# A change to a kernel

A Trainium2 kernel in raw Bass. Each change is traced through the code before it is run; then its result is given, and at the end why.

## The inputs

From the reference program:

~~~python
D_MODEL = 1024
BATCH = 1
SEQ = 256
DEPTH = 2
N_EVEN = (DEPTH + 1) // 2
N_ODD = DEPTH // 2
N_Q_HEADS = 8
N_KV_HEADS = 2
HEAD_DIM = 64
Q_GROUP = N_Q_HEADS // N_KV_HEADS
WINDOW = 128
ATTN_BLOCK = 128
ALIBI_MAX = 8.0
CONV_WIDTH_B = D_MODEL // 2
CONV_GROUPS_B = 8
CONV_K_B = 3
Q_DIM = N_Q_HEADS * HEAD_DIM
KV_DIM = N_KV_HEADS * HEAD_DIM
EVEN_IN = Q_DIM + 2 * KV_DIM + 3 * CONV_WIDTH_B
EVEN_MIX = Q_DIM + CONV_WIDTH_B
EVEN_SPLITS = (Q_DIM, Q_DIM + KV_DIM, Q_DIM + 2 * KV_DIM, Q_DIM + 2 * KV_DIM + CONV_WIDTH_B, Q_DIM + 2 * KV_DIM + 2 * CONV_WIDTH_B)
LRU_WIDTH = D_MODEL
LRU_HEADS = 8
LRU_HEAD_DIM = LRU_WIDTH // LRU_HEADS
CONV_K_C = 4
LRU_C = 8.0
D_FF = (D_MODEL * 7) // 2
N_EXPERTS = 8
TOP_K = 2
MOE_BLOCK = 128
NORM_EPS = 1e-6
NEG_INF = -1e30
ROPE_THETA = 10000.0
Q_BLOCK = 128
BIG = 1e9
NSA_HEADS = 8
NSA_KV_GROUPS = 2
NSA_HEADS_PER_GROUP = NSA_HEADS // NSA_KV_GROUPS
CMP_BLOCK = 32
CMP_STRIDE = 16
CMP_HIDDEN = 256
SLC_BLOCK = 64
SLC_TOPK = 16
def setup_inputs(seed=0):
    out = dict(first_inputs(seed))
    for name, value in second_inputs(seed + 1).items():
        if name != "x":
            out[name + "_2"] = value
    return out
def setup_inputs(seed=0):
    import zlib
    import numpy as np
    out = dict(_drawn_inputs(seed))
    spreads = {}
    factors = {'hy_q_gain': 6.118,
     'hy_k_gain': 2.854,
     'rg_gate_a_b': 50.456,
     'rg_gate_x_b': 28.748,
     'cmp_pos_k_2': 32.298,
     'cmp_pos_v_2': 3.238,
     'diff_lk1_2': 5.555,
     'diff_lk2_2': 8.0,
     'sgu_norm_2': 7.964,
     'b_merge_2': 8.0,
     'hy_sinks': 8.0,
     'diff_subln_2': 2.954}
    for name, (base, spread) in spreads.items():
        noise = np.random.default_rng([zlib.crc32(name.encode()), seed]).standard_normal(out[name].shape)
        drawn = base * np.exp(spread * noise) if base else spread * noise
        out[name] = __import__('jax').numpy.asarray(drawn.astype(out[name].dtype))
    for name, factor in factors.items():
        out[name] = (out[name] * factor).astype(out[name].dtype)
    return out
~~~

## The kernel

This version passes the check below. Parts that the changes do not touch are left out, as marked.

~~~python
import numpy as np
import math
from collections import deque
from contextlib import ExitStack
from dataclasses import dataclass
from itertools import product
import concourse.bass as bass
from concourse import mybir
from concourse.alu_op_type import AluOpType as ALU
F32 = mybir.dt.float32
F32R = mybir.dt.float32r
I32 = mybir.dt.int32
# ... lines 13 to 15 left out
DFF, DFF2, NE = 3584, 2816, 8
EPS = 1e-6
NEG = -1e30
C_ID, C_MASK, C_D, C_IOTA, C_UT, C_ONES = 0, 128, 384, 640, 768, 896
# ... lines 20 to 26 stand in the diff
        self.sem, self.n = (on.sem, on.total) if on else (sem, 0)
        self.value = {k: self.n + i + 1 for i, k in enumerate(keys)}
        self.total = self.n + len(self.value)
    def of(self, *key):
        return self.sem, self.value[key]
    def by(self, *key):
        self.n += self.step
        assert self.value[key] == self.n, (self.sem, key, self.n)
        return self.sem, self.step
# ... lines 36 to 38 left out
    def of(self, *key):
        return self.whole.of(self.kind, *key)
    def by(self, *key):
        return self.whole.by(self.kind, *key)
class Steps:
    def __init__(self, sem):
        self.sem, self.n = sem, 0
    def by(self):
        self.n += 1
        return self.sem, 1
    def of(self):
        return self.sem, self.n
# ... lines 51 to 67 left out
    def start(self, g):
        self.side.append(g)
# ... lines 70 to 76 left out
def skip(n):
    for _ in range(n):
        yield False
# ... lines 80 to 96 left out
def program(nc, A, out):
    with ExitStack() as ctx:
        def sem(name):
            return ctx.enter_context(nc.semaphore(name))
        def signal(name, *keys, on=None):
            return Signal(None if on else sem(name), list(product(*keys)), on)
        top = [16512]
        def at(name, shape, dt, off=None):
            if off is None:
                off = top[0]
                n = 4
                for k in shape[1:]:
                    n *= k
                top[0] += (n + 31) // 32 * 32
            return nc.alloc_sbuf_tensor_at(name, shape, dt, offset=off)
# ... lines 112 to 119 left out
        XHI = at("XHI", [128, 8, 256], F32R)
        XLO = at("XLO", [128, 8, 256], F32R)
        XNO = top[0]
        XN = at("XN", [128, 2, 1024], F32)
# ... lines 124 to 166 left out
        rW = at("rW", [128, 2, 8, 128], F32, XNO)
        mHI = at("mHI", [128, 28, 128], F32R, base)
# ... lines 169 to 179 stand in the diff
        vY = at("vY", [128, 1024], F32, base)
        vG = at("vG", [128, 2, 128], F32, base + 26624)
# ... lines 182 to 221 left out
        B = [ctx.enter_context(nc.psum_tensor(f"B{i}", [128, 512], F32)) for i in range(8)]
# ... lines 223 to 237 left out
        LG, L2, T1, T2, E1, E2, T8, MK, GT, P1 = (small(16) for _ in range(10))
        m1, m2, i1, i2, ex, g1, g2, den = (small(2) for _ in range(8))
        cm, RG, R2, LOW = small(1), small(8), small(1), small(8)
# ... lines 241 to 249 left out
        def cst(c, n):
            return CST[:, c:c + n]
# ... lines 252 to 255 left out
        def R(t):
            return t.bitcast(F32)
# ... lines 258 to 261 left out
        def tile(t):
            return slice(t * 128, t * 128 + 128)
        def half(h):
            return slice(h * 512, h * 512 + 512)
# ... lines 266 to 399 left out
        lin = sem("lin")
        def use(j):
            return lin, used[j]
        def fin(name, t, b=0):
            return lin, fins[(name, t, b)]
        fill = [sem(f"w{i}") for i in range(NRAW + NX)]
        hi, lo = signal("hi", range(NP)), signal("lo", range(NP))
        T, H = range(2), range(2)
        norms = [0, 1, 2, 3, 4, 8, 9, 13, 14]
        x_in = [sem("x0"), sem("x1")]
        id_in, par_in, cst_in, pos_in, rout_in, rw_in = (sem("in_" + k) for k in ("id", "par", "cst", "pos", "rout", "rw"))
        gain_in = [sem("g0"), sem("g1")]
        mix_in = {k: sem("in_" + k) for k in ("w2k", "w2v", "gwt", "gn")}
        out_ok = [sem("out0"), sem("out1")]
# ... lines 414 to 417 left out
        xn, xt, xhi = (signal(k, norms, T, H) for k in ("xn", "xt", "xhi"))
        xlo = signal("xlo", norms, T, H)
        xadd = signal("xadd", [1, 2, 3, 8, 9, 13, 14], T, H)
        dve = Steps(sem("dve_steps"))
# ... lines 422 to 432 left out
        silu, hm, htr, hhi, hlo = (Signal(sem(k), fkeys) for k in ("silu", "hm", "htr", "hhi", "hlo"))
# ... lines 434 to 442 left out
        EX = range(NE)
        route, rt8, mk = signal("route", T, on=hs), signal("rt8", T, on=hsq), signal("mk", T, on=hnm)
# ... lines 445 to 454 stand in the diff
        in_pe, in_dve = [], []
        for x in EX:
            in_pe += [("pick", x, 0), ("pick", x, 1), ("slot", x)]
# ... lines 458 to 463 left out
        second_pe, second_dve = Signal(sem("second_pe"), in_pe), Signal(sem("second_dve"), in_dve)
        vpick, vslot, vused, vtr, vcm = (View(second_pe, k) for k in ("pick", "slot", "used", "tr", "cm"))
        vg, vx, vr, vhm, vh, vy, vadd = (View(second_dve, k) for k in ("g", "x", "r", "hm", "h", "y", "add"))
        vsl = signal("vsl", EX, range(7))
# ... lines 468 to 471 left out
        glo_ = signal("glo", LL, T, on=hz)
# ... lines 473 to 533 left out
        nev = Signal(sem("nev"), parts)
# ... lines 535 to 550 left out
        ntt = Signal(sem("ntt"), parts)
        npv = Signal(sem("npv"), parts)
# ... lines 553 to 576 left out
        def mbank(e, cb, b):
            return (14 * e + 2 * cb + b) % 4
# ... lines 579 to 581 left out
        def gate_pair(n, part, c):
            return 8 + n * 4 + part * 2 + c
        LAM0 = [0.8 - 0.6 * math.exp(-0.3 * l) for l in range(L)]
# ... lines 585 to 590 stand in the diff
            return 50 + m
        def RE(m):
            return 59 + m
# ... lines 594 to 603 left out
        def sync(e):
            def pieces_to(n):
                for j in range(fed[0], n):
# ... lines 607 to 609 left out
                    elif i >= NRAW:
# ... lines 611 to 613 left out
            def gains(s):
                e.dma_start(G[:, s % 2, :], bc(rows[s], [128, 1024])).then_inc(gain_in[s % 2], 16)
# ... lines 616 to 622 left out
            e.dma_start(CST[:, 0:128], A["cst"][:, 0:128]).then_inc(id_in, 16)
# ... lines 624 to 628 left out
            e.dma_start(CST[:, 128:C_N], A["cst"][:, 128:C_N]).then_inc(cst_in, 16)
            e.dma_start(POSI[:, :], A["pos"]).then_inc(pos_in, 16)
            pieces_to(9)
            gains(1)
            pieces_to(15)
            e.wait_ge(*xn.of(0, 1, 1))
            gains(2)
# ... lines 636 to 639 left out
            e.wait_ge(*xn.of(1, 1, 1))
            gains(3)
            pieces_to(PL["rx0"][0] + 15)
            e.wait_ge(*xn.of(2, 1, 1))
            gains(4)
# ... lines 645 to 652 stand in the diff
            with e.If(over > 128):
                n = 0
                for x in EX:
                    srcs = [A[k][x, cb, p] for cb in range(7) for k in ("m_g", "m_u") for p in range(4)]
                    srcs += [A["m_d"][x, h, p] for h in range(2) for p in range(14)]
                    for src in srcs:
# ... lines 659 to 662 left out
                        e.dma_start(vW[:, n % 2, :], src).then_inc(v_in[n % 2], 16)
                        n += 1
            for l in LL:
                s0, p = 5 + 5 * l, PL[l]
                if l == 0:
# ... lines 668 to 673 stand in the diff
                for n, k in enumerate("cab"):
                    pieces_to(p["m" + k][1][3] + 14)
                    e.wait_ge(*gz.of(l, n, 1, 1))
                    gains(s0 + 2 + n)
# ... lines 678 to 681 left out
                if s0 + 5 < len(rows):
                    pieces_to(p["f"][0][0][0] + 15)
                    e.wait_ge(*xn.of(s0 + 3, 1, 1))
                    gains(s0 + 5)
            pieces_to(NP)
            for t in T:
                e.wait_ge(*xn.of(14, t, 1))
                e.dma_start(out[tile(t), :], XN[:, t, :]).then_inc(out_ok[t], 16)
# ... lines 690 to 748 left out
        def tensor(e):
            clock = Clock()
            free, met = [None] * 8, {}
            def emptied(b, by):
                if free[b]:
                    e.wait_ge(*free[b])
                free[b] = by
# ... lines 756 to 763 left out
            def linear(name, lhs, known, bank, by, on=None):
                for w in groups[name]:
                    wh, wl = halves(w, w.n)
                    xh, xl = lhs(w.kt, w.t)
                    b = bank(w.t, w.b)
                    fresh(w, known(w.kt, w.t))
                    if w.start:
                        emptied(b, by(w.t, w.b))
                    e.matmul(B[b][:, 0:w.n], lhsT=xh, rhs=wh, start=w.start, stop=False)
                    e.matmul(B[b][:, 0:w.n], lhsT=xh, rhs=wl, start=False, stop=False)
                    i = e.matmul(B[b][:, 0:w.n], lhsT=xl, rhs=wh, start=False, stop=w.fin)
                    if w.done:
                        i.then_inc(lin, 1)
                    if w.fin and on:
                        on(w.t, w.b)
                    clock.tick()
# ... lines 780 to 792 left out
            def transposes(b, srcs, at=0):
                for i, s in enumerate(srcs):
                    r = e.transpose(B[b][:, tile(at + i)], s, ID)
                return r
# ... lines 797 to 801 left out
            def turn(s, t, h):
                e.wait_ge(*xn.of(s, t, h))
                emptied(6 + h, xlo.of(s, t, h))
                transposes(6 + h, [XN[:, t, tile(h * 4 + i)] for i in range(4)]).then_inc(*xt.by(s, t, h))
# ... lines 806 to 889 left out
            def recur():
# ... lines 891 to 896 left out
                linear("ro", tiles(rOHI, rOLO), lambda kt, t: rlo.of(kt), lambda t, h: t * 2 + h,
                       lambda t, h: xadd.of(3, t, h), on=lambda t, h: clock.start(turn_job(3, 0)) if (t, h) == (0, 1) else None)
            def m_route(t):
# ... lines 900 to 902 left out
                for kt in range(8):
                    if kt % 4 == 0:
                        e.wait_ge(*xlo.of(3, t, kt // 4))
                    e.matmul(B[t][:, 0:16], lhsT=XHI[:, kt, tile(t)], rhs=RWS[:, kt, :], start=(kt == 0), stop=False,
                             skip_group_check=True)
                    i = e.matmul(B[t][:, 0:8], lhsT=XLO[:, kt, tile(t)], rhs=RWS[:, kt, 0:8], start=False,
                                 stop=(kt == 7), skip_group_check=True)
                i.then_inc(*route.by(t))
            def m_sums(t):
                emptied(2 + t, p1.of(t))
                e.wait_ge(*mk.of(t))
                if t:
                    e.matmul(B[3][:, 0:8], lhsT=cst(C_ONES, 128), rhs=MK[:, 0:8], start=True, stop=False)
                e.matmul(B[2 + t][:, 0:8], lhsT=cst(C_UT, 128), rhs=MK[:, t * 8:t * 8 + 8], start=(t == 0),
                         stop=True).then_inc(*psum.by(t))
# ... lines 918 to 924 stand in the diff
            def m_slots(x):
# ... lines 926 to 944 stand in the diff
                e.wait_ge(*mhm.of(x, cb))
# ... lines 946 to 958 stand in the diff
                n = 0
                for x in EX:
                    e.wait_ge(*vg.of(x))
                    for h in H:
                        if h:
# ... lines 964 to 971 stand in the diff
                    for t in T:
                        r = e.matmul(B[7][:, 256:257], lhsT=vG[:, t, :], rhs=GT[:, t * 8 + x:t * 8 + x + 1],
                                     start=(t == 0), stop=(t == 1))
                    r.then_inc(*vslot.by(x))
                    for cb in range(7):
                        if cb:
                            e.wait_ge(*vhm.of(x, cb - 1))
                        for j in range(2):
                            for p in range(4):
                                e.wait_ge(v_in[n % 2], 16 * (n // 2 + 1))
                                for kk in range(2):
                                    r = e.matmul(B[j][:, :], lhsT=vX[:, p * 2 + kk, :], rhs=vW[:, n % 2, half(kk)],
# ... lines 984 to 1005 left out
            def experts():
# ... lines 1007 to 1013 left out
                emptied(4, glo.of(0, 0))
                emptied(5, glo.of(0, 1))
                for h in H:
                    m_pick(0, 4 + h, h, 0)
                    m_pick(0, 4 + h, h, 1)
                emptied(6, cnt.of(0))
                for t in T:
                    r = e.matmul(B[6][:, 0:8], lhsT=cst(C_ONES, 128), rhs=MK[:, t * 8:t * 8 + 8], start=(t == 0),
                                 stop=(t == 1))
                r.then_inc(*cnt_mm.by(0))
                def first_slots():
                    yield from skip(8)
                    m_slots(0)
                clock.start(first_slots())
# ... lines 1028 to 1041 stand in the diff
                        if h == 0:
                            clock.start(m_combine(x, 0))
                    if x == 3:
# ... lines 1045 to 1051 left out
                for _ in m_combine(NE - 1, 1):
                    pass
# ... lines 1054 to 1259 left out
        def vector(e):
# ... lines 1261 to 1276 left out
            def scale(s, t):
# ... lines 1278 to 1300 left out
            def add_to(t, h, b):
                return e.tensor_tensor(X[:, t, half(h)], X[:, t, half(h)], B[b][:, :], ALU.add)
# ... lines 1303 to 1325 left out
            def h_unit(u):
# ... lines 1327 to 1339 left out
                e.tensor_tensor(hSK[:, c], par(P_SINK + 2 * j, 2), hMX[:, c], ALU.subtract).then_inc(*hnm.by(u))
# ... lines 1341 to 1349 left out
                e.tensor_tensor(hOLO[:, j, tile(t)], B[7][:, 0:128], R(hOHI[:, j, tile(t)]), ALU.subtract).then_inc(*hol.by(u))
# ... lines 1351 to 1360 left out
            def h_gate(m):
                yield from skip(3)
                e.wait_ge(*chi.of(m))
                e.tensor_tensor(hOLO[:, 4 + m, :], hCV[:, m, :], R(hOHI[:, 4 + m, :]), ALU.subtract).then_inc(*clo.by(m))
            def hy():
# ... lines 1366 to 1381 left out
                for h in range(8):
                    e.tensor_scalar(hB[:, h, :], cst(C_D, 256), 2.0 ** -(h + 1), None, ALU.mult).then_inc(*hb.by(h))
# ... lines 1384 to 1388 left out
                def on(i, _):
                    b = i % 4
                    e.wait_ge(*fin("hw", i))
# ... lines 1392 to 1403 left out
            def f_hidden(f, HI, LO, HS, cb, t, n):
                v = slice(cb * 4, cb * 4 + n // 128)
                e.wait_ge(*silu.of(f, cb, t))
                e.wait_ge(*fin((f, cb), t, 1))
# ... lines 1408 to 1411 left out
                e.tensor_tensor(LO[:, v, tile(t)], blk128(B[6 + t][:, 0:n]), R(HI[:, v, tile(t)]),
                                ALU.subtract).then_inc(*hlo.by(f, cb, t))
# ... lines 1414 to 1422 left out
            def tables():
                e.wait_ge(*rwh.of(0))
                e.tensor_tensor(RWS[:, :, 8:16], RWF, R(RWS[:, :, 0:8]), ALU.subtract).then_inc(*rws.by(1))
# ... lines 1426 to 1468 left out
            def r_channel(m):
# ... lines 1470 to 1487 left out
                e.tensor_tensor(rOLO[:, m, :], rY[:, m, :], R(rOHI[:, m, :]), ALU.subtract).then_inc(*rlo.by(m))
            def recur():
                run("rx0")
                e.wait_ge(*fin("rx0", 0))
# ... lines 1492 to 1514 left out
            def m_rank(t):
                e.wait_ge(*psum.of(t))
                e8 = slice(t * 8, t * 8 + 8)
                e.scalar_tensor_tensor(P1[:, e8], B[2 + t][:, 0:8], 1.0, MK[:, e8], ALU.add, ALU.mult).then_inc(*p1.by(t))
            def m_onehot(x, t):
                if x == 0:
# ... lines 1521 to 1527 stand in the diff
                e.tensor_tensor(XLO[:, quad(h), tile(x % 2)], blk128(B[b][:, :]), R(XHI[:, quad(h), tile(x % 2)]),
                                ALU.subtract).then_inc(*glo.by(x, h))
            def m_gates():
# ... lines 1531 to 1538 left out
                after(e.tensor_tensor(g2, g1, ex, ALU.mult))
                e.tensor_tensor(v3(GT), v3(E2), b3(g2), ALU.mult)
                after(e.tensor_tensor(v3(T8), v3(E1), b3(g1), ALU.mult))
                e.tensor_tensor(GT, GT, T8, ALU.add).then_inc(*gt.by(0))
# ... lines 1543 to 1557 stand in the diff
                e.wait_ge(*msl.of(x, cb))
                e.wait_ge(*fin((x, cb, "u"), 0))
                e.tensor_tensor(mS[:, cb % 2, :], mS[:, cb % 2, :], B[mbank(x, cb, 1)][:, :], ALU.mult).then_inc(*mhm.by(x, cb))
                yield from skip(4)
# ... lines 1562 to 1567 stand in the diff
                    if (x, h, t) == (0, 0, 0):
                        e.wait_ge(*xadd.of(3, 1, 1))
                    add_to(t, h, b).then_inc(*madd.by(x, h, t))
                    yield from skip(1)
            def m_second():
                n = 0
                for x in EX:
                    if x == 0:
                        e.wait_ge(*use(PL["m"][4][1][1][13]))
                    for t in T:
                        r = e.tensor_scalar(vG[:, t, :], cst(C_IOTA, 128), 128.0, P1[:, t * 8 + x:t * 8 + x + 1],
# ... lines 1579 to 1599 left out
                    for t in T:
                        for h in H:
                            e.wait_ge(*vcm.of(x, t, h))
                            add_to(t, h, 7).then_inc(*vadd.by(x, t, h))
            def experts():
# ... lines 1605 to 1614 left out
                m_onehot(0, 0)
                m_top(1, 1)
                m_rank(1)
                m_onehot(0, 1)
                e.wait_ge(*late.of(1))
                e.tensor_tensor(ex, m2, m1, ALU.subtract).then_inc(*gexd.by(0))
                m_split(0, 0, 4)
                m_split(0, 1, 5)
                rests(PL["m"][0][0][0][0][0] + 7)
                m_gates()
                def first_slots():
                    yield from skip(9)
                    m_weight(0)
                clock.start(first_slots())
# ... lines 1629 to 1639 stand in the diff
                            clock.start(m_combine(x, 0))
                    if x == 3:
                        e.wait_ge(*cnt.of(0))
                        over = e.value_load(CNTI[0:1, 0:1], min_val=0, max_val=S)
                    if x == 4:
                        clock.rest()
# ... lines 1646 to 1655 stand in the diff
                    spread(4, t)
                for t in T:
                    for h in H:
                        split(4, t, h)
            def g_job(l):
# ... lines 1661 to 1669 left out
                for t in T:
# ... lines 1671 to 1677 left out
                    e.tensor_tensor(aOLO[:, 8:12, tile(t)], blk128(B[7][:, :]), R(aOHI[:, 8:12, tile(t)]),
                                    ALU.subtract).then_inc(*glo_.by(l, t))
# ... lines 1680 to 1686 left out
            def q_job(l, t):
# ... lines 1688 to 1702 left out
                for g in range(2):
                    s, d = upper(g)[1], aQ[t][:, g * 4:g * 4 + 4, :]
                    e.wait_ge(*qhi.of(l, t, g))
                    e.tensor_tensor(d[s], blk128(B[6 + g][:, :])[s], R(d[s]), ALU.subtract).then_inc(*qlo.by(l, t, g))
                    yield False
            def k_job(l, t):
# ... lines 1709 to 1721 left out
                src = B[6][:, :].rearrange("p (b g c) -> p g b c", g=2, c=128)
# ... lines 1723 to 1726 left out
            def c_job(l):
# ... lines 1728 to 1731 left out
                for kv in range(2):
# ... lines 1733 to 1740 left out
                    e.tensor_tensor(cXS[:, kv, :, 30:60], cX[:, kv], R(cXS[:, kv, :, 0:30]), ALU.subtract).then_inc(*cxl.by(l, kv))
# ... lines 1742 to 1748 left out
            def cmp_job(l):
# ... lines 1750 to 1758 left out
                e.tensor_tensor(aVB[:, :, :], bc(B[7][:, 0:64].unsqueeze(1), [128, 8, 64]),
                                bc(cst(C_IND, 8).unsqueeze(2), [128, 8, 64]), ALU.mult).then_inc(*cvb.by(l))
# ... lines 1761 to 1765 left out
                for t in T:
# ... lines 1767 to 1774 left out
                    e.tensor_tensor(p3, p3, b8(mx), ALU.subtract).then_inc(*pcx.by(l, t))
# ... lines 1776 to 1783 left out
                    if t == 0:
                        e.wait_ge(*cle.of(l))
                        e.scalar_tensor_tensor(nlam, pr[:, 3:4], -LAM0[l], pr[:, 2:3], ALU.add, ALU.subtract).then_inc(*cnl.by(l))
                    yield from skip(5)
            def n_unit(l, u):
# ... lines 1789 to 1816 left out
                e.tensor_tensor(aOLO[:, j, tile(t)], B[7][:, 0:128], R(aOHI[:, j, tile(t)]), ALU.subtract).then_inc(*nlo.by(l, u))
            def d_unit(l, u):
# ... lines 1819 to 1835 left out
                if h == 3:
# ... lines 1837 to 1849 left out
                    e.tensor_tensor(aOLO[:, 4:8, tile(t)], blk128(dT[:, :]), R(aOHI[:, 4:8, tile(t)]),
                                    ALU.subtract).then_inc(*dlo.by(l, t))
            def x_job(l, c, t):
                yield from skip(5)
                e.wait_ge(*xmh.of(l, c, t))
                e.scalar_tensor_tensor(XLO[:, quad(c), tile(t)], blk128(B[6 + c][:, :]), 0.5, R(XHI[:, quad(c), tile(t)]),
                                       ALU.mult, ALU.subtract).then_inc(*xml.by(l, c, t))
# ... lines 1857 to 1901 left out
        def scalar(e):
            clock, made = Clock(), [0]
            def casts(n):
                for j in range(made[0], n):
                    c = plan[j][1]
                    if j >= NHI:
                        e.wait_ge(*use(j - NHI))
                    e.wait_ge(fill[slots[j][0]], 16 * slots[j][1])
                    e.copy(WHI[:, j % NHI, 0:c], raw(j, c)).then_inc(*hi.by(j))
# ... lines 1911 to 1922 left out
            def round_x(s, t, h):
                e.wait_ge(*xt.of(s, t, h))
                e.copy(XHI[:, quad(h), tile(t)], blk128(B[6 + h][:, :])).then_inc(*xhi.by(s, t, h))
            def square_job(s, t, h):
                yield from skip(1)
                e.wait_ge(*xadd.of(s, t, h))
# ... lines 1929 to 1940 left out
            def h_prep(t):
                e.wait_ge(*fin("hkv", t))
# ... lines 1943 to 1948 left out
                e.activation(hKT[:, :, tile(t)], blk128(B[7][:, 0:256]), ACT.Copy, scale=par(P_KG)).then_inc(*hk_ok.by(t))
                e.wait_ge(*hqt.of(t))
                e.wait_ge(*hqg.of(0))
                e.activation(hQT[:, :, tile(t)], blk128(B[6][:, :]), ACT.Copy, scale=QG).then_inc(*hq_ok.by(t))
# ... lines 1953 to 1975 left out
            def hy():
# ... lines 1977 to 1989 left out
                def q(t, _):
                    e.wait_ge(*fin("hq", t))
# ... lines 1992 to 1997 left out
                def on(i, _):
                    if i >= 8:
                        clock.start(h_gate(i - 8))
                    elif i % 2 == 0:
                        m = i // 2
                        e.wait_ge(*fin("hw", i))
# ... lines 2004 to 2012 left out
            def ffn(f, s, ncols, HI, HS):
                for cb, n in enumerate(ncols):
                    def on(t, b):
# ... lines 2016 to 2018 left out
                        e.wait_ge(*fin((f, cb), t, 0))
# ... lines 2020 to 2026 left out
            def tables():
# ... lines 2028 to 2032 left out
                e.activation(sh, ang, ACT.Sin, scale=0.5).then_inc(*tab_act.by("sh"))
                yield from skip(6)
                e.wait_ge(*tab.of("al"))
                e.activation(su, al, ACT.Exp, scale=-0.0625).then_inc(*tab_act.by("u"))
            def r_turn(t):
                e.wait_ge(*fin("rx0", t))
# ... lines 2039 to 2042 left out
            def r_channel(m):
# ... lines 2044 to 2051 left out
                e.activation(rM[:, m, :], rR[:, m, :], ACT.Tanh, scale=SP4[:, m:m + 1]).then_inc(*rth.by(m))
# ... lines 2053 to 2056 left out
                e.activation(rR[:, m, :], rR[:, m, :], ACT.Exp, scale=SP8[:, m:m + 1]).then_inc(*rex.by(m))
# ... lines 2058 to 2066 left out
            def recur():
# ... lines 2068 to 2070 left out
                def x_out(i, _):
                    e.wait_ge(*fin("rx", i))
                    e.copy(rX[:, 4 + i, 3:259], B[i][:, 0:256]).then_inc(*rxb.by(4 + i))
                def y_out(m, _):
                    e.wait_ge(*fin("ry", m))
# ... lines 2076 to 2082 left out
            def m_round(x, h, b):
                e.wait_ge(*pick.of(x, h))
                e.copy(XHI[:, quad(h), tile(x % 2)], blk128(B[b][:, :])).then_inc(*ghi.by(x, h))
            def m_slots(x):
                e.wait_ge(*mtt.of(x))
# ... lines 2088 to 2099 stand in the diff
                e.wait_ge(*mtr.of(x, cb))
                if cb == 0 and x:
                    e.wait_ge(*fin((x - 1, "d", 1), 0))
                e.copy(mHI[:, quad(cb), :], blk128(B[4][:, :])).then_inc(*mhi.by(x, cb))
            def m_scaled(x, h):
                e.wait_ge(*rg.of(x))
# ... lines 2106 to 2112 stand in the diff
                    for cb in range(7):
                        e.wait_ge(*vused.of(n + 3))
                        if cb:
# ... lines 2116 to 2119 left out
            def experts():
# ... lines 2121 to 2127 left out
                m_round(0, 0, 4)
                m_round(0, 1, 5)
                e.wait_ge(*gexd.of(0))
                e.activation(ex, ex, ACT.Exp).then_inc(*gex.by(0))
                def first_slots():
                    yield from skip(8)
                    m_slots(0)
                clock.start(first_slots())
                def silu_out(x, cb):
                    def on(t, b):
                        e.wait_ge(*fin((x, cb, "g"), 0))
                        if cb >= 2 or x:
                            e.wait_ge(*mtr.of(x if cb >= 2 else x - 1, cb - 2 if cb >= 2 else cb + 5))
# ... lines 2141 to 2151 stand in the diff
                        e.wait_ge(*cnt.of(0))
                        over = e.value_load(CNTI[0:1, 0:1], min_val=0, max_val=S)
                    if x == 4:
# ... lines 2155 to 2159 left out
                for h in H:
                    for t in T:
                        e.wait_ge(*madd.of(7, h, t))
# ... lines 2163 to 2206 left out
            def cmp_job(l):
                yield from skip(124)
                for kv in range(2):
                    e.wait_ge(*fin((l, "rot"), 0, 3 + kv))
# ... lines 2211 to 2226 left out
                e.activation(GS, GA, ACT.Exp, scale=-1.0).then_inc(*cge.by(l))
# ... lines 2228 to 2285 left out
            def x_job(l, c, t):
                yield from skip(4)
                e.wait_ge(*xmt.of(l, c, t))
                e.activation(XHI[:, quad(c), tile(t)], blk128(B[6 + c][:, :]), ACT.Copy, scale=0.5).then_inc(*xmh.by(l, c, t))
            def mixer(l):
# ... lines 2291 to 2294 left out
                def uv_out(t, b):
                    e.wait_ge(*fin((l, "uv"), t, b))
                    e.activation((gU, gV)[b][:, t, :], B[pair(b, t)][:, :], ACT.Gelu_apprx_tanh).then_inc(*(gu, gv)[b].by(l, t))
                def q_out(t, _):
                    e.wait_ge(*fin((l, "q"), t))
                    e.copy(sQ[:, t, :], B[pair(2, t)][:, :]).then_inc(*qraw.by(l, t))
                def kv_out(t, _):
                    e.wait_ge(*fin((l, "kv"), t))
# ... lines 2303 to 2305 left out
                def cm_out(t, _):
                    e.wait_ge(*fin((l, "cm"), t))
# ... lines 2308 to 2312 left out
                def rot_out(t, b):
                    if b >= 3:
                        return
                    e.wait_ge(*fin((l, "rot"), t, b))
                    src = B[pair(5 + b, t)][:, :]
                    if b == 2:
                        e.copy(bV[:, t, :], src).then_inc(*vbc.by(l, t))
                        return
                    e.wait_ge(*(brp.of(l, 0, t) if b else ctt.of(l, t)))
                    e.copy(sQ[:, t, :], src).then_inc(*braw.by(l, b, t))
# ... lines 2323 to 2327 left out
                for n, k in enumerate("cab"):
                    Z = aZ if n else aMX
                    for c in range(2):
                        def gate(t, _):
                            e.wait_ge(*gz.of(l, n, c, t))
                            e.activation(Z[:, t, half(c)], Z[:, t, half(c)], ACT.Tanh, scale=0.5).then_inc(*gs.by(l, n, c, t))
# ... lines 2334 to 2345 left out
        with nc.Block() as blk:
            @blk.sync
            def _(e):
                sync(e)
            @blk.tensor
            def _(e):
                tensor(e)
            @blk.vector
            def _(e):
                vector(e)
            @blk.scalar
            def _(e):
                scalar(e)
            @blk.gpsimd
            def _(e):
# ... lines 2361 to 2371 left out
def _constants():
# ... lines 2373 to 2391 left out
    half = np.arange(32, dtype=np.float32)
# ... lines 2393 to 2481 left out
~~~

## The check

Each version is built for the chip and then run in the instruction-level simulator with its race detector on. The run must end, and the outputs must be finite and agree with the reference within bounds. A version can fail by a data race, a semaphore race, a deadlock, NaN or inf, wrong values, a read of memory that it has not written, or a refusal by the build. The simulator fills memory that was never written with NaN and refuses most reads of bytes that still belong to an earlier tile. The race detector takes semaphore waits and drains, with what follows from them, as order. Queue order serves between TensorE's matmuls and transposes, except in the row-tile case below; on another engine it does not order a compute instruction's write after an earlier compute instruction's read, whatever the distance. It also counts as data races, when nothing orders them, two engines on one PSUM bank and 32-partition quadrant, reads included; two matmuls from different row tiles of one tiling mode into one bank and quadrant; and two Pool instructions in which different Q7 cores both read or both write the same 16 partitions, the cores being counted from each operand's start partition. A wait on an engine's compute instruction covers its earlier compute instructions. Most reads of SBUF or PSUM bytes last written under another tensor's name are refused, padding included.

## Change 1, to the kernel above

~~~diff
--- before.py
+++ after.py
@@ -20,7 +20,7 @@
 C_CMA, C_CMM, C_IND, C_IO8, C_INVF, C_TU, C_I2, C_N = 1024, 1056, 1088, 1096, 1104, 1136, 1264, 1294
 P_QG, P_KG, P_HCW, P_RCW, P_RCB, P_GAB, P_GXB, P_LAM = 0, 1, 2, 14, 46, 54, 62, 70
 P_SUB, P_SGB, P_POS, P_SINK, P_LQ, P_N = 78, 80, 88, 152, 160, 168
-NRAW, NX, NHI = 13, 8, 9
+NRAW, NX, NHI = 13, 6, 9
 class Signal:
     def __init__(self, sem, keys, on=None):
         self.step = 1
@@ -169,11 +169,15 @@
         mLO = at("mLO", [128, 28, 128], F32R, base + 14336)
         o = base + 28672
         mS = at("mS", [128, 2, 512], F32, o)
-        mY = at("mY", [128, 512], F32, o + 4096)
-        mG = at("mG", [128, 2, 2, 128], F32, o + 6144)
-        mT = at("mT", [128, 2, 256], F32, o + 8192)
+        mYH = at("mYH", [128, 512], F32R, o + 4096)
+        mYL = at("mYL", [128, 512], F32R, XNO + 12288)
+        mG = at("mG", [128, 2, 2, 128], F32R, o + 6144)
+        mT = at("mT", [128, 2, 256], F32R, o + 8192)
         XRAW, XRAWR = pieces("XRAW", NX, o + 10240)
-        assert o + 10240 + NX * 4096 <= 229344
+        o += 10240 + NX * 4096
+        XNH = at("XNH", [128, 2, 1024], F32R, o)
+        XNL = at("XNL", [128, 2, 1024], F32R, XNO)
+        assert o + 8192 <= 229344
         vX = at("vX", [128, 8, 128], F32, base)
         vH = at("vH", [128, 28, 128], F32, base + 4096)
         vW = at("vW", [128, 2, 1024], F32, base + 18432)
@@ -445,10 +449,14 @@
         psum, p1, late = signal("psum", T, on=htt), signal("p1", T, on=hpp), signal("late", T, on=hol)
         low, gex, cnt_mm, cnt, gt = (signal(k, [0]) for k in ("low", "gex", "cnt_mm", "cnt", "gt"))
         mg = signal("mg", EX, T)
-        pick, ghi, glo = (signal(k, EX, H) for k in ("pick", "ghi", "glo"))
+        firsts = list(product(range(2), H))
+        quarters = list(product((2, 4, 6), range(4)))
+        pick = Signal(sem("pick"), firsts + list(product((2, 4, 6), range(4), H)))
+        ghi, glo = (Signal(sem(k), firsts + quarters) for k in ("ghi", "glo"))
+        xnh, xnl = signal("xnh", T, H), signal("xnl", T, H)
         mtt, mtc, rg = (signal(k, EX) for k in ("mtt", "mtc", "rg"))
         msl, mhm, mtr, mhi, mlo = (signal(k, EX, range(7)) for k in ("msl", "mhm", "mtr", "mhi", "mlo"))
-        my = signal("my", EX, H)
+        my, myl = signal("my", EX, H), signal("myl", EX, H)
         gexd, tab_act = signal("gexd", [0]), signal("tab_act", ["sh", "u"])
         mcm, madd = signal("mcm", EX, H, T), signal("madd", EX, H, T)
         v_in = [sem("v_in0"), sem("v_in1")]
@@ -585,6 +593,8 @@
         rows = [A["gains"][k:k + 1, :] for k in range(5)]
         for l in range(L):
             rows += [A["b_bm"][l, k] for k in (2, 0, 1)] + [A["gains"][5 + 2 * l + k:6 + 2 * l + k, :] for k in range(2)]
+        def gathered(x, kt):
+            return glo.of(x, kt // 4) if x < 2 else glo.of(x // 2 * 2, kt // 2)
         def RC(m):
             return 9 + 4 * m
         def RS(m):
@@ -645,8 +655,6 @@
             e.wait_ge(*xt.of(2, 1, 1))
             e.dma_start(rW[:, :, :, :], A["r_ga"]).then_inc(rw_in, 16)
             pieces_to(PL["m"][0][0][0][0][0] + 22)
-            e.wait_ge(*xn.of(3, 1, 1))
-            gains(5)
             pieces_to(PL["m"][5][0][0][0][0] + 12)
             e.wait_ge(*cnt.of(0))
             over = e.value_load(CNTI[0:1, 0:1], min_val=0, max_val=S)
@@ -668,6 +676,9 @@
                     pieces_to(p["u"][0] + 14)
                     e.wait_ge(*use(p["u"][0] - 1))
                     mixer_loads(0)
+                    e.wait_ge(*xadd.of(3, 1, 1))
+                    e.wait_ge(*mcm.of(7, 1, 1))
+                    gains(5)
                 pieces_to(p["u"][0] + 15)
                 e.wait_ge(*xn.of(s0 - 1, 1, 1))
                 gains(s0 + 1)
@@ -918,7 +929,7 @@
             def m_pick(x, b, h, t):
                 e.wait_ge(*mg.of(x, t))
                 for i in range(4):
-                    r = e.matmul(B[b][:, tile(i)], lhsT=XN[:, t, tile(h * 4 + i)], rhs=mG[:, x % 2, t, :],
+                    r = e.matmul(B[b][:, tile(i)], lhsT=XN[:, t, tile(h * 4 + i)], rhs=R(mG[:, t, x % 2, :]),
                                  start=(t + i == 0), stop=(t == 1), skip_group_check=True)
                 if t:
                     r.then_inc(*pick.by(x, h))
@@ -926,19 +937,40 @@
                 k = x % 2
                 emptied(7, rg.of(x))
                 e.wait_ge(*gt.of(0))
-                transposes(7, [mG[:, k, t, :] for t in T])
                 for t in T:
-                    r = e.matmul(B[7][:, 256:257], lhsT=mG[:, k, t, :], rhs=GT[:, t * 8 + x:t * 8 + x + 1],
+                    e.wait_ge(*mg.of(x, t))
+                transposes(7, [R(mG[:, t, k, :]) for t in T])
+                for t in T:
+                    r = e.matmul(B[7][:, 256:257], lhsT=R(mG[:, t, k, :]), rhs=GT[:, t * 8 + x:t * 8 + x + 1],
                                  start=(t == 0), stop=(t == 1))
                 r.then_inc(*mtt.by(x))
-            def m_gather(x):
+            def m_gather_1():
                 yield from skip(14)
                 for h in H:
-                    emptied(7, glo.of(x, h))
-                    m_pick(x, 7, h, 0)
+                    emptied(7, glo.of(1, h))
+                    m_pick(1, 7, h, 0)
                     yield from skip(1)
-                    m_pick(x, 7, h, 1)
+                    m_pick(1, 7, h, 1)
                     yield from skip(5)
+                m_slots(1)
+            def m_gather(x):
+                yield from skip(4)
+                for q in range(4):
+                    for n, (src, b, by) in enumerate(((XNH, 0, ghi), (XNL, 1, glo))):
+                        b += q % 2 * 2
+                        e.wait_ge(*(xnl if n else xnh).of(1, 1))
+                        e.wait_ge(*mg.of(x + 1, 1))
+                        emptied(b, by.of(x, q))
+                        for i in range(2):
+                            for t in T:
+                                r = e.matmul(B[b][:, i * 256:i * 256 + 256], lhsT=src[:, t, tile(q * 2 + i)],
+                                             rhs=mG[:, t, :, :].rearrange("p a c -> p (a c)"), start=(t == 0), stop=(t == 1))
+                        r.then_inc(*pick.by(x, q, n))
+                        yield from skip(1)
+                    yield from skip(5)
+                m_slots(x)
+            def m_slots_later(x):
+                yield from skip(24)
                 m_slots(x)
             def m_hidden(x, cb):
                 yield from skip(2)
@@ -946,13 +978,14 @@
                 emptied(4, mlo.of(x, cb))
                 transposes(4, [mS[:, cb % 2, tile(i)] for i in range(4)]).then_inc(*mtr.by(x, cb))
             def m_combine(x, h):
-                yield from skip(3)
+                yield from skip(4)
                 for t, b in ((0, 7), (1, 5 + h)):
                     if t == 0:
-                        e.wait_ge(*my.of(x, h))
+                        e.wait_ge(*myl.of(x, h))
                         e.wait_ge(*mtc.of(x))
                     emptied(b, madd.of(x, h, t))
-                    e.matmul(B[b][:, :], lhsT=mT[:, x % 2, tile(t)], rhs=mY[:, :], start=True,
+                    e.matmul(B[b][:, :], lhsT=mT[:, x % 2, tile(t)], rhs=mYH[:, :], start=True, stop=False)
+                    e.matmul(B[b][:, :], lhsT=mT[:, x % 2, tile(t)], rhs=mYL[:, :], start=False,
                              stop=True).then_inc(*mcm.by(x, h, t))
                     yield from skip(1)
             def m_second():
@@ -964,8 +997,10 @@
                             e.wait_ge(*vx.of(x, 0))
                         for i in range(4):
                             for t in T:
-                                r = e.matmul(B[7][:, tile(i)], lhsT=XN[:, t, tile(h * 4 + i)], rhs=vG[:, t, :],
-                                             start=(t == 0), stop=(t == 1))
+                                e.matmul(B[7][:, tile(i)], lhsT=R(XNH[:, t, tile(h * 4 + i)]), rhs=vG[:, t, :],
+                                         start=(t == 0), stop=False)
+                                r = e.matmul(B[7][:, tile(i)], lhsT=R(XNL[:, t, tile(h * 4 + i)]), rhs=vG[:, t, :],
+                                             start=False, stop=(t == 1))
                         r.then_inc(*vpick.by(x, h))
                     e.wait_ge(*vx.of(x, 1))
                     transposes(7, [vG[:, t, :] for t in T])
@@ -1028,14 +1063,18 @@
                 for x in EX:
                     if x:
                         clock.start(m_combine(x - 1, 1))
-                    if x + 1 < NE:
-                        clock.start(m_gather(x + 1))
+                    if x == 0:
+                        clock.start(m_gather_1())
+                    elif x > 1 and x % 2 == 0:
+                        clock.start(m_slots_later(x + 1))
                     xk = lambda kt, t: (XHI[:, kt, tile(x % 2)], XLO[:, kt, tile(x % 2)])
                     for cb in range(7):
                         for b, k in enumerate("gu"):
-                            linear((x, cb, k), xk, lambda kt, t: glo.of(x, kt // 4), lambda t, _: mbank(x, cb, b),
+                            linear((x, cb, k), xk, lambda kt, t: gathered(x, kt), lambda t, _: mbank(x, cb, b),
                                    lambda t, _: (msl, mhm)[b].of(x, cb))
                         clock.start(m_hidden(x, cb))
+                    if x % 2 and x + 1 < NE:
+                        clock.start(m_gather(x + 1))
                     for h in H:
                         linear((x, "d", h), lambda kt, t: (mHI[:, kt, :], mLO[:, kt, :]), lambda kt, t: mlo.of(x, kt // 4),
                                lambda t, _: 5 + h, lambda t, _: my.of(x, h))
@@ -1521,7 +1560,9 @@
                     e.wait_ge(*p1.of(t))
                 elif x >= 2:
                     e.wait_ge(*mtt.of(x - 2))
-                e.tensor_scalar(mG[:, x % 2, t, :], cst(C_IOTA, 128), P1[:, t * 8 + x:t * 8 + x + 1], None,
+                    if x >= 4:
+                        e.wait_ge(*pick.of(x // 2 * 2 - 2, 3, 1))
+                e.tensor_scalar(mG[:, t, x % 2, :], cst(C_IOTA, 128), P1[:, t * 8 + x:t * 8 + x + 1], None,
                                 ALU.is_equal).then_inc(*mg.by(x, t))
             def m_split(x, h, b):
                 e.wait_ge(*ghi.of(x, h))
@@ -1543,15 +1584,41 @@
             def m_weight(x):
                 e.wait_ge(*mtc.of(x))
                 e.tensor_copy(RG[:, x:x + 1], B[7][:, 256:257]).then_inc(*rg.by(x))
-            def m_gather(x):
+            def m_gather_1():
                 yield from skip(9)
-                m_onehot(x, 0)
-                m_onehot(x, 1)
+                m_onehot(1, 0)
+                m_onehot(1, 1)
                 yield from skip(2)
                 for h in H:
                     yield from skip(6)
-                    m_split(x, h, 7)
+                    m_split(1, h, 7)
                 yield from skip(5)
+                m_weight(1)
+            def m_rest():
+                yield from skip(20)
+                for t in T:
+                    for h in H:
+                        e.wait_ge(*xnh.of(t, h))
+                        e.wait_ge(*pick.of(1, 1))
+                        e.tensor_tensor(XNL[:, t, half(h)], XN[:, t, half(h)], R(XNH[:, t, half(h)]),
+                                        ALU.subtract).then_inc(*xnl.by(t, h))
+                        yield from skip(5)
+            def m_onehots(x):
+                yield from skip(90)
+                for k in range(2):
+                    m_onehot(x + k, 0)
+                    m_onehot(x + k, 1)
+            def m_gather(x):
+                yield from skip(6)
+                for q in range(4):
+                    e.wait_ge(*pick.of(x, q, 1))
+                    e.wait_ge(*ghi.of(x, q))
+                    e.tensor_copy(XLO[:, q * 2:q * 2 + 2, :], B[1 + q % 2 * 2][:, :].rearrange("p (a c) -> p a c", c=256)
+                                  ).then_inc(*glo.by(x, q))
+                    yield from skip(7)
+                m_weight(x)
+            def m_weight_later(x):
+                yield from skip(25)
                 m_weight(x)
             def m_hidden(x, cb):
                 v = quad(cb)
@@ -1562,6 +1629,10 @@
                 e.wait_ge(*mhi.of(x, cb))
                 e.tensor_tensor(mLO[:, v, :], blk128(B[4][:, :]), R(mHI[:, v, :]), ALU.subtract).then_inc(*mlo.by(x, cb))
             def m_combine(x, h):
+                yield from skip(1)
+                e.wait_ge(*my.of(x, h))
+                e.scalar_tensor_tensor(mYL[:, :], B[5 + h][:, :], RG[:, x:x + 1], R(mYH[:, :]), ALU.mult,
+                                       ALU.subtract).then_inc(*myl.by(x, h))
                 yield from skip(4)
                 for t, b in ((0, 7), (1, 5 + h)):
                     e.wait_ge(*mcm.of(x, h, t))
@@ -1629,11 +1700,19 @@
                 for x in EX:
                     if x:
                         clock.start(m_combine(x - 1, 1))
-                    if x + 1 < NE:
-                        clock.start(m_gather(x + 1))
+                    if x == 0:
+                        clock.start(m_gather_1())
+                    elif x == 1:
+                        clock.start(m_rest())
+                    elif x % 2 == 0:
+                        clock.start(m_weight_later(x + 1))
+                    if x % 2 and x + 1 < NE:
+                        clock.start(m_onehots(x + 1))
                     for cb in range(7):
                         run((x, cb, "g"), lead=6)
                         run((x, cb, "u"), on=lambda t, b: clock.start(m_hidden(x, cb)), lead=6)
+                    if x % 2 and x + 1 < NE:
+                        clock.start(m_gather(x + 1))
                     for h in H:
                         run((x, "d", h), lead=6)
                         if h == 0:
@@ -1646,10 +1725,8 @@
                         with e.If(over > 128):
                             m_second()
                 clock.rest()
-                e.wait_ge(*mcm.of(7, 1, 0))
-                add_to(0, 1, 7).then_inc(*madd.by(7, 1, 0))
-                e.wait_ge(*mcm.of(7, 1, 1))
-                add_to(1, 1, 6).then_inc(*madd.by(7, 1, 1))
+                for _ in m_combine(7, 1):
+                    pass
                 for t in T:
                     scale(4, t)
                 for t in T:
@@ -2088,12 +2165,32 @@
                 if x >= 2:
                     e.wait_ge(*mcm.of(x - 2, 1, 1))
                 e.copy(mT[:, x % 2, :], B[7][:, 0:256]).then_inc(*mtc.by(x))
-            def m_gather(x):
+            def m_gather_1():
                 yield from skip(10)
                 for h in H:
                     yield from skip(6)
-                    m_round(x, h, 7)
+                    m_round(1, h, 7)
                 yield from skip(5)
+                m_slots(1)
+            def m_tokens():
+                yield from skip(60)
+                for t in T:
+                    for h in H:
+                        e.wait_ge(*xn.of(3, t, h))
+                        e.copy(XNH[:, t, half(h)], XN[:, t, half(h)]).then_inc(*xnh.by(t, h))
+                        yield from skip(8)
+            def m_gather(x):
+                yield from skip(5)
+                for q in range(4):
+                    e.wait_ge(*pick.of(x, q, 0))
+                    if q == 0:
+                        e.wait_ge(*fin((x - 1, 6, "u"), 0))
+                    e.copy(XHI[:, q * 2:q * 2 + 2, :], B[q % 2 * 2][:, :].rearrange("p (a c) -> p a c", c=256)
+                           ).then_inc(*ghi.by(x, q))
+                    yield from skip(7)
+                m_slots(x)
+            def m_slots_later(x):
+                yield from skip(24)
                 m_slots(x)
             def m_hidden(x, cb):
                 yield from skip(3)
@@ -2106,7 +2203,7 @@
                 e.wait_ge(*fin((x, "d", h), 0))
                 if (x, h) != (0, 0):
                     e.wait_ge(*mcm.of(x if h else x - 1, 0 if h else 1, 1))
-                e.activation(mY[:, :], B[5 + h][:, :], ACT.Copy, scale=RG[:, x:x + 1]).then_inc(*my.by(x, h))
+                e.activation(mYH[:, :], B[5 + h][:, :], ACT.Copy, scale=RG[:, x:x + 1]).then_inc(*my.by(x, h))
             def m_second():
                 n = 0
                 for x in EX:
@@ -2141,11 +2238,16 @@
                         e.activation(mS[:, cb % 2, :], B[mbank(x, cb, 0)][:, :], ACT.Silu).then_inc(*msl.by(x, cb))
                     return on
                 for x in EX:
-                    if x + 1 < NE:
-                        clock.start(m_gather(x + 1))
+                    if x == 0:
+                        clock.start(m_gather_1())
+                        clock.start(m_tokens())
+                    elif x > 1 and x % 2 == 0:
+                        clock.start(m_slots_later(x + 1))
                     for cb in range(7):
                         run((x, cb, "g"), on=silu_out(x, cb), lead=7)
                         run((x, cb, "u"), on=lambda t, b: clock.start(m_hidden(x, cb)), lead=7)
+                    if x % 2 and x + 1 < NE:
+                        clock.start(m_gather(x + 1))
                     for h in H:
                         run((x, "d", h), on=lambda t, b: m_scaled(x, h) if not (x == 4 and h) else None, lead=7)
                     if x == 3:
~~~

### Trace

**Step 1, the hunks in order.**
- `NX` goes from 8 to 6, so the ring of extra raw pieces shrinks.
- Buffers: `mY` becomes `mYH` plus `mYL` at `XNO + 12288`. `mG` and `mT` become F32R. `XNH` is new, and `XNL` lies over `XN`.
- Signals: `pick`, `ghi` and `glo` get pair and quarter keys. `xnh`, `xnl` and `myl` are new, and `gathered` picks a key.
- Sync: `gains(5)` moves behind `mcm(7,1,1)`.
- PE: `mG` is indexed `[t, x % 2]`. `m_gather_1` serves expert 1 in bank 7, and `m_gather(x)` serves a pair in banks 0 to 3. `m_slots_later` is new, and combine uses two matmuls after `skip(4)`.
- PE `m_second` reads `XNH` and `XNL`. In `experts`, the gather starts before the down projection.
- Vector: one-hot waits, `m_rest`, `m_onehots`, pair `m_gather`, `m_weight_later`, and `myl` in combine. The tail now uses `m_combine(7, 1)`.
- Scalar: `m_tokens`, pair `m_gather`, `m_slots_later`, and `mYH`.

**Step 2, space.** The ring loses 2 × 4096 = 8192 bytes and `XNH` [128, 2, 1024] adds 8192. `mYH` keeps the 2048 bytes of `mY`. The end stays where the old assertion had it: o + 10240 + 24576 + 8192 = o + 43008, and the old sum was o + 10240 + 32768 = o + 43008. It fits as before.

**Step 3, can `XNL` over `XN` lose data?** `XNL` has 8192 bytes, exactly those of `XN`. The write is `XN - XNH`, element on element. It waits `xnh.of(t, h)`, which follows the scalar read of `XN`, and `pick.of(1, 1)`, which is the last PE pick from `XN`. The later readers in `m_gather` and `m_second` use the new names. This closes on those two waits.

**Step 4, `mYL`.** It spans `XNO + 12288` to `XNO + 14336`, past `XN`. The moved `gains(5)`, slot 1 of `G`, suggests that half of `G` lies there, though the allocation line is left out. `gains(5)` now waits `mcm.of(7, 1, 1)`, the last reader of `mYL`. Rewriting `mYL` waits `my.of(x, h)`, and scalar issues that only after the previous `mcm`. Uses of B[5+h] run scalar first, then vector after `my`, then the PE after `myl`. No collision is found.

**Step 5, one-hot reuse and operands.** `m_onehot(2, t)` waits `mtt.of(0)`, and `m_onehot(4, t)` waits `mtt.of(2)` and `pick.of(2, 3, 1)`. `m_onehot(5, t)` waits `mtt.of(3)` and the same pick. All PE readers of each slot are covered. The gather matmul pairs F32R with F32R, with 2 × 128 = 256 columns. Two groups of 256 fp32 fill one 2 KiB bank and run one after the other, so the second `start` clears only bits, as the Trainium skill's PSUM page states. In `m_pick` and `m_slots` both operands are F32 through `R`.

**Step 6, `XHI`/`XLO` for the next pair.** Scalar at q = 0 waits `fin((x - 1, 6, "u"), 0)`, after which no matmul reads the old pair. Vector waits `ghi.of(x, q)`, which follows it. `gathered(3, 7)` gives `glo.of(2, 3)`, the last quarter. The key order (2,0)…(2,3) matches the loop. This is sound.

**Step 7, bank 7 between the gather's tail and `m_combine(x, 0)`.** Both are now live in the down projection. Can their order on PE and vector disagree? Take x = 1. `linear` ticks once per w, and one half of the projection has 28 row blocks (`mHI` has 28), so 28 ticks. Count ticks from the start of `m_gather(2)`; work after `skip(n)` runs on the tick after n yields.

PE gather: `skip(4)` takes ticks 1–4. q0 runs at ticks 5 and 6, then `skip(5)` covers 7–11. The period is 7, so q1 is at 12, q2 at 19, q3 at 26 and 27. The last `skip(5)` covers 28–32, and `m_slots(2)` runs at tick 33. PE combine starts after tick 28, `skip(4)` covers 29–32, and its t = 0 work also runs at tick 33. The gather was appended to `side` first, so with the list walked forward `m_slots(2)` is issued first.

Vector gather: `skip(6)` covers 1–6, then q0 is at 7, q1 at 14, q2 at 21, q3 at 28. `skip(7)` covers 28–34, so `m_weight(2)` runs at tick 35. Vector combine starts after tick 28: `skip(1)` takes 29, `myl` is issued at 30, `skip(4)` covers 30–33, and `e.wait_ge(*mcm.of(1, 0, 0))` comes at tick 34.

**Step 8, following that order.** PE `m_slots(2)` runs `emptied(7, rg.of(2))`, leaving `free[7] = rg(2)`. PE combine then runs `emptied(7, madd.of(1, 0, 0))`, which first waits `rg(2)`. Only after it comes the matmul that gives `mcm(1, 0, 0)`. On vector, the wait for `mcm(1, 0, 0)` stands at tick 34, before `m_weight(2)`, whose copy gives `rg(2)`, at tick 35. PE waits for vector's later instruction and vector waits for PE's later one. Each queue is in order, so neither moves.

**Step 9, does anything open that cycle?** Scalar `m_gather(2)` has quarters at ticks 6, 13, 20 and 27 and `m_slots(2)` at 34, giving `mtc(2)`. That helps only `m_weight(2)`, which vector has not reached. `rg` has one producer, `m_weight`. The body of `Clock.tick` and the vector `run` are left out. A backward walk of `side` would issue PE's combine first and avoid the cycle, and a different tick count in `run` would shift vector. Both are uncertain; `start` is seen to append only.

**Step 10, the other places for the same pattern.** `m_slots_later` on PE acts at tick 25 of an even expert, and `m_weight_later` on vector at tick 26. `m_combine(x - 1, 1)` acts on PE at ticks 5 and 6 and on vector at 6 and 7. Those orders agree. `m_onehots` is due at tick 91 of 7 × 2 × 8 = 112, before the PE gather needs `mg`. That also supports one tick per row block.

**Step 11, weighing.** Space, aliasing, one-hot reuse and the bank 0–3 handover hold. The printed skips give opposite orders for bank 7 at x = 1: slots before combine on PE, combine before weight on vector. If the clock walks its jobs forward and ticks once per block, the forecast is a hang on every schedule, first met in expert 1's down projection. The remaining doubt is the unseen clock body.

Verdict before the run: it deadlocks (chance of passing: 30 in 100).

### Result

The version deadlocked.

~~~text
DeadlockException: Deadlock detected!
simulate(): machine quiescent with 64 timeline(s) still parked — deadlock:
  core 0 I-21510: parked on SemWait { wait: SyncWait { sync_type: semaphore, id: 223, ant_name: Some("mcm"), wait_mode: sem_ge_imm, wait_value: Some(5), wait_reg: None }, receive_overhead_ns: 7 }
  core 0 I-26621: parked on SemWait { wait: SyncWait { sync_type: semaphore, id: 100, ant_name: Some("lin"), wait_mode: sem_ge_imm, wait_value: Some(317), wait_reg: None }, receive_overhead_ns: 4 }
  core 0 I-30379: parked on SemWait { wait: SyncWait { sync_type: semaphore, id: 140, ant_name: Some("ms"), wait_mode: sem_ge_imm, wait_value: Some(9), wait_reg: None }, receive_overhead_ns: 35 }
[cut]
~~~

## Trying a fix

Steps 7 and 8 found this fault. The line waiting for mcm at 5 is vector's wait on mcm(1,0,0), since 4 + 0 + 0 + 1 = 5. Delaying all three engines' slot work keeps combine first; pairs 4 and 6 share these generators.

~~~diff
--- before.py
+++ after.py
@@ -969,4 +969,5 @@
                         yield from skip(1)
                     yield from skip(5)
+                yield from skip(2)
                 m_slots(x)
             def m_slots_later(x):
@@ -1617,4 +1618,5 @@
                                   ).then_inc(*glo.by(x, q))
                     yield from skip(7)
+                yield from skip(2)
                 m_weight(x)
             def m_weight_later(x):
@@ -2189,4 +2191,5 @@
                            ).then_inc(*ghi.by(x, q))
                     yield from skip(7)
+                yield from skip(2)
                 m_slots(x)
             def m_slots_later(x):
~~~

PE now issues combine's bank 7 matmuls at tick 33 and `m_slots(2)` at 35. Vector adds at 34 and runs `m_weight(2)` at 37, after scalar's copy at 36. Both orders agree, and all of it ends before the half's tick 56. No space or count changes. The clock body is unseen, and a race hidden by the hang may still show, so some doubt stays. Chance of passing: 77 in 100.

The patched version passed the check.

The run confirms that the patched orders finish; it was not run on a chip, and no hunk was tested alone. The patch cures the cycle by moving the pair's slot work two ticks later on PE, scalar and vector; no overlap of the change is dropped. The order still rests on tick counts, by a clock body left out of print. Bringing vector's `m_weight(x)` before its combine, with scalar's copy earlier too, would be another place, untried.

## Why change 1 failed

The rule comes from the code's `emptied`, which makes PE wait for the last registered release of a bank, and from each queue taking its waits in order: every engine has to meet one bank's uses in the same order. The former kernel started the gather at the head of the expert, so its slots were long past when this combine began.

A chip would hang too (not run): the Trainium skill's hang page lists unsatisfiable semaphore waits as a cause.

The trace in hindsight. Steps 7 and 8 decided it, and they hold. The printed messages show vector's half of the cycle, the wait for `mcm` at 5; PE's wait for `rg(2)` is not among the lines printed and follows from the code. Steps 7 and 9 rested on the left-out clock body: that jobs walk forward in start order and that each row block ticks once. The deadlock and the pass of the patched version, which changes nothing but skip counts, both fit that reading, though neither shows the body. Step 4's place for half of `G` was a guess from a left-out allocation, and the pass does not settle where it lies. The trace named no second fault, and the run showed none.

To carry over. When background jobs on several engines share a PSUM bank and one is moved beside another, count the ticks on each engine and check that the uses of the bank come in one order on the producer and on every consumer.
